# A change to a kernel

A Trainium2 kernel in raw Bass. Each change is traced through the code before it is run; then its result is given, and at the end why.

## The inputs

From the reference program:

~~~python
D_MODEL = 1024
BATCH = 1
SEQ = 256
DEPTH = 2
N_MIXERS = 4
ALPHA = (2 * DEPTH) ** 0.25
BETA = (8 * DEPTH) ** -0.25
LN_EPS = 1e-5
ML_HEADS = 4
ML_DV = D_MODEL // ML_HEADS
ML_DK = ML_DV // 2
ML_CHUNK = 64
ML_IN = 2 * ML_HEADS * ML_DK + 2 * D_MODEL + 4 * ML_HEADS
GLA_HEADS = 4
GLA_DK = D_MODEL // 2 // GLA_HEADS
GLA_DV = D_MODEL // GLA_HEADS
GLA_RANK = 16
GLA_TAU = 16.0
GLA_CHUNK = 32
GLA_IN = 2 * GLA_HEADS * GLA_DK + 2 * D_MODEL + 2 * GLA_RANK
LRU_WIDTH = D_MODEL
LRU_BLOCKS = 4
LRU_BW = LRU_WIDTH // LRU_BLOCKS
CONV_WIDTH = 4
LRU_C = 8.0
LRU_IN = 2 * LRU_WIDTH
MLA_HEADS = 8
MLA_NOPE = 128
MLA_ROPE = 64
MLA_DV = 128
MLA_Q_RANK = 384
MLA_KV_RANK = 256
MLA_IN = MLA_Q_RANK + MLA_KV_RANK + MLA_ROPE
ROPE_THETA = 10000.0
Q_BLOCK = 128
N_EXPERTS = 16
EXPERT_FF = 1024
CAPACITY_FACTOR = 2
N_MLSTM = (DEPTH - 0 + N_MIXERS - 1) // N_MIXERS
N_GLA = (DEPTH - 1 + N_MIXERS - 1) // N_MIXERS
N_LRU = (DEPTH - 2 + N_MIXERS - 1) // N_MIXERS
HEAD_DIM = 64
def setup_inputs(seed=0):
    out = dict(first_inputs(seed))
    for name, value in second_inputs(seed + 1).items():
        if name != "x":
            out[name + "_2"] = value
    for name, value in third_inputs(seed + 2).items():
        if name != "x":
            out[name + "_3"] = value
    return out
def setup_inputs(seed=0):
    import zlib
    import numpy as np
    out = dict(_drawn_inputs(seed))
    spreads = {}
    factors = {'mlstm_norm_g': 3.41,
     'gla_norm_g': 3.893,
     'l0_norm_g_2': 4.005,
     'l0_nsa_gate_b_2': 5.298,
     'l0_cmp_pe_k_2': 8.0,
     'mem_norm_g_2': 8.0,
     'pool_scale_3': 2.822,
     'c_w_in_3': 5.794,
     'c_w_out_3': 5.714,
     'rel_bias_3': 8.0,
     'final_norm_3': 2.789}
    for name, (base, spread) in spreads.items():
        noise = np.random.default_rng([zlib.crc32(name.encode()), seed]).standard_normal(out[name].shape)
        drawn = base * np.exp(spread * noise) if base else spread * noise
        out[name] = jnp.asarray(drawn.astype(out[name].dtype))
    for name, factor in factors.items():
        out[name] = (out[name] * factor).astype(out[name].dtype)
    return out
~~~

## The kernel

This version passes the check below. Parts that the changes do not touch are left out, as marked.

~~~python
import math
from contextlib import ExitStack, contextmanager
import numpy as np
import concourse.bass as bass
from concourse import mybir
F32 = mybir.dt.float32
F32R = mybir.dt.float32r
I32 = mybir.dt.int32
ALU = mybir.AluOpType
ACT = mybir.ActivationFunctionType
AX = mybir.AxisListType.X
P = 128
T = 256
TT = T // P
D = 1024
DC = D // P
# ... lines 17 to 19 left out
SLOTS = 12
# ... lines 21 to 35 left out
QUADS = E * CAP // P
EQ = P // CAP
HD = 64
# ... lines 39 to 96 left out
class Machine:
    def __init__(self, nc, ctx, consts):
        self.nc = nc
        self.ctx = ctx
# ... lines 101 to 119 left out
        self.xT_r = self.place("xT_halves", [P, DC, 2, T], F32R, self.at["xT"])
# ... lines 121 to 126 left out
        self.ps = ctx.enter_context(nc.psum_tensor("accumulators", [P, 8, BANK], F32))
        self.sets = [[ctx.enter_context(nc.semaphore(f"set{k}_{i}")) for i in range(SET)] for k in range(2)]
# ... lines 129 to 131 left out
        self.block = None
        self.entered = ctx.enter_context(nc.semaphore("stage_entered"))
        self.cleared = ctx.enter_context(nc.semaphore("set_cleared"))
# ... lines 135 to 137 left out
        self.slot_loaded = [ctx.enter_context(nc.semaphore(f"slot{i}_loaded")) for i in range(SLOTS)]
        self.used = ctx.enter_context(nc.semaphore("weights_used"))
        self.high_ready = ctx.enter_context(nc.semaphore("high_ready"))
        self.low_ready = ctx.enter_context(nc.semaphore("low_ready"))
        self.loads = [0] * SLOTS
        self.half_free = [[0, 0] for _ in range(SLOTS)]
        self.high_free = [0] * HIGHS
        self.use_count = 0
        self.units, self.pieces = [], []
# ... lines 147 to 152 stand in the diff
        self.norm_made = ctx.enter_context(nc.semaphore("norm_made"))
        self.norms = 0
        self.router = self.small[:, 228:228 + DC * CAP].rearrange("p (c e) -> p c e", c=DC)
        self.router_loaded = ctx.enter_context(nc.semaphore("router_loaded"))
        self.routers = 0
        self.router_zeroed = ctx.enter_context(nc.semaphore("router_zeroed"))
        self.compressor_loaded = ctx.enter_context(nc.semaphore("compressor_loaded"))
        self.columns_loaded = ctx.enter_context(nc.semaphore("columns_loaded"))
        self.columns, self.column_start = {}, 488
        self.column_rows = self.work[:, 5888:6144].rearrange("p (k n) -> p k n", k=2)
        self.gate_w_loaded = ctx.enter_context(nc.semaphore("gate_w_loaded"))
        self.gate_bias_loaded = ctx.enter_context(nc.semaphore("gate_bias_loaded"))
        self.constants_loaded = ctx.enter_context(nc.semaphore("constants_loaded"))
    def place(self, name, shape, dt=F32, offset=None):
        return self.nc.alloc_sbuf_tensor_at(name, shape, dt, offset=self.at[name] if offset is None else offset)
# ... lines 168 to 170 left out
        return v
    def add_unit(self, stream, u, parts, sizes):
# ... lines 173 to 179 stand in the diff
            q = min(range(HIGHS), key=lambda i: (self.high_free[i], i))
            home = RING + q // 2
            piece = Piece(len(self.pieces), stream, u, at, size, q, max(self.high_free[q], *self.half_free[home]))
# ... lines 183 to 187 left out
        if not sizes:
            self.use_count += 1
            if slot >= RING:
                for q in (2 * (slot - RING), 2 * (slot - RING) + 1):
                    after = max(after, self.high_free[q])
# ... lines 193 to 196 left out
    def add_pair(self, stream, u):
# ... lines 198 to 203 left out
        slot, after = 2 * pair, quarters(pair)
# ... lines 205 to 242 left out
    def highs(self, act, end):
        while self.highs_made < min(end, len(self.pieces)):
            p = self.pieces[self.highs_made]
            if p.start == 0:
                p.stream.wait_loaded(act, p.unit)
            if p.after > 0:
                act.wait_ge(self.used, p.after)
            act.copy(p.high(), p.raw()).then_inc(self.high_ready, 1)
            self.highs_made += 1
    def lows(self, dve, end):
        while self.lows_made < min(end, len(self.pieces)):
            p = self.pieces[self.lows_made]
            dve.wait_ge(self.high_ready, p.n + 1)
            dve.tensor_tensor(p.low(), p.raw(), p.high().bitcast(F32), ALU.subtract).then_inc(self.low_ready, 1)
            self.lows_made += 1
# ... lines 258 to 282 left out
        for _ in range(n):
# ... lines 284 to 299 left out
        entries, before = self.entries, self.stages - 1
# ... lines 301 to 325 left out
    def wait_xT(self, pe, c):
        if self.xT_made is not None:
            self.xT_made(pe, c)
            if c == DC - 1:
                if self.late is None:
                    pe.sem_inc(self.entered, 1)
                self.xT_made = None
class Piece:
    def __init__(self, n, stream, unit, start, size, buffer, after):
        self.n, self.stream, self.unit, self.start, self.size, self.buffer, self.after = n, stream, unit, start, size, buffer, after
    def raw(self):
        return self.stream.slot(self.unit)[:, self.start:self.start + self.size]
    def high(self):
        return self.stream.m.highs_r[:, self.buffer, 0:self.size]
    def low(self):
        return self.stream.m.ring_r[:, self.stream.slots[self.unit], self.start:self.start + self.size]
# ... lines 342 to 349 stand in the diff
            if u in extra:
                slot, full, end, pieces = m.add_extra(self, u)
            elif u < pairs:
                slot, full, end, pieces = m.add_pair(self, u)
            else:
                slot, full, end, pieces = m.add_unit(self, u, parts, sizes[u] if sizes else ())
# ... lines 356 to 360 left out
    def slot(self, u):
        if u < self.pairs:
            return self.m.ring[:, self.slots[u]:self.slots[u] + 2, :].rearrange("p k n -> p (k n)")
        return self.m.ring[:, self.slots[u], :]
# ... lines 365 to 368 left out
    def load(self, sp, u, part=None):
        if part is not None:
            (_, src), = self.parts[u]
# ... lines 372 to 379 stand in the diff
                if c < n:
                    return home[:, c * D:(c + 1) * D]
                c -= n
        return self.slot(u)[:, c * D:(c + 1) * D]
    def load_extra(self, sp, u):
        (_, src), = self.parts[u]
        c = 0
        for home, n in self.m.extra_homes(self.slots[u]):
            sp.dma_start(home, src[:, c * D:(c + n) * D]).then_inc(self.m.extra_loaded[self.slots[u]], 16)
# ... lines 389 to 391 left out
    def wait_loaded(self, eng, u):
        if u in self.extra:
# ... lines 394 to 399 stand in the diff
        eng.wait_ge(self.m.used, self.end[u])
    def piece(self, i):
        return self.pieces[0][0].n + i
    def last_piece(self):
        return self.pieces[-1][-1].n
# ... lines 405 to 411 stand in the diff
            width = sum(n for _, n in pieces)
            per = min(DC, SLOT // width // 4 * 4)
            step = per
            while step * width > PIECE:
# ... lines 416 to 420 left out
            for c in range(0, DC, per):
                at, parts = 0, []
                for col, n in pieces:
                    parts.append((lambda slot, at=at, n=n, per=per, width=width: slot[:, 0:per * width].rearrange("p (c n) -> p c n", c=per)[:, :, at:at + n],
                                  wv[:, c:c + per, col:col + n]))
# ... lines 426 to 432 stand in the diff
        p, width = self.at(u, c), self.widths[u]
        a = c % self.step[u] * width
        return p.high()[:, a:a + width], p.low()[:, a:a + width]
    def begin_chunk(self, eng, u, c):
        if c % self.step[u] == 0:
            self.at(u, c).wait(eng)
    def end_chunk(self, ins, u, c):
        if c % self.step[u] == self.step[u] - 1:
            ins.then_inc(self.m.used, 1)
    def wait_done(self, eng, u):
        self.wait_used(eng, self.first[u] + DC // self.per[u] - 1)
def rows_stream(m, w, rows):
    wv = w.rearrange("(c p) n -> p c n", p=P)
    units = [[(lambda slot: slot.rearrange("p (c n) -> p c n", c=2), wv[:, c:c + 2, :])] for c in range(0, rows // P, 2)]
# ... lines 447 to 449 left out
    units = [[(lambda slot: slot, w[q, a, e])] for q in range(QUADS) for w in ws for a in range(DC // 4) for e in range(EQ)][:-EQ]
    rows = wd.rearrange("(q e) (p c) n -> q c e p n", e=EQ, p=P)[QUADS - 1]
    ends = [[(lambda slot, k=k: slot[:, k * D:(k + 1) * D], rows[c, e + k]) for k in range(2)] for c in range(DC // 2, DC) for e in range(0, EQ, 2)]
    stream = Stream(m, units + ends, (), len(units), EXTRA)
# ... lines 454 to 458 left out
    units = [[(lambda slot: slot.rearrange("p (c n) -> p c n", c=DC), w[:, :, u * T:(u + 1) * T])] for u in range(D_FF // T) for w in ws]
    return Stream(m, units, [(PIECE, PIECE)] * len(units))
PASSES = ((0, 0), (0, 1), (1, 0))
def three(pe, out, left, right, start, stop, **kw):
    for i, (a, b) in enumerate(PASSES):
        last = pe.matmul(out, left[a], right[b], start=(start and i == 0), stop=(stop and i == 2), **kw)
    return last
def chain(eng, sem, start=0):
# ... lines 467 to 478 left out
    def __init__(self, m, scratch, gain=None, final=None, rows=None, out=None, eps=1e-6):
        self.m, self.gain, self.final, self.gain_rows, self.out, self.eps = m, gain, final, rows, out, eps
        self.diagonal = [scratch[:, t * P:(t + 1) * P] for t in range(TT)]
        self.sums = m.small[:, 0:8].rearrange("p (r t h) -> p r t h", r=2, t=TT)
        self.rstd = m.small[:, 8:12].rearrange("p (r t) -> p r t", r=2)
        self.warm = m.small[:, 12:13]
        self.together = 4
        self.rows_place = m.arena[:, ARENA - TT * D:].rearrange("p (t n) -> p t n", t=TT)
# ... lines 487 to 531 left out
        gain = self.m.columns[self.gain] if self.gain is not None else None
# ... lines 533 to 543 left out
        def root(r, t):
            roots[0] += 1
            act.wait_ge(s["mean_ready"], roots[0])
            f = self.rstd[:, r, t:t + 1]
            act.activation(f, f, ACT.Sqrt).then_inc(s["std_ready"], 1)
# ... lines 549 to 552 left out
        ahead = 0
# ... lines 554 to 573 left out
        gain = self.m.columns[self.gain] if self.gain is not None else None
# ... lines 575 to 586 left out
        def root(r, t):
            f = self.rstd[:, r, t:t + 1]
            dve.wait_ge(s["std_ready"], self.means)
            link(dve.reciprocal(f, f))
            return f
# ... lines 592 to 595 left out
            dve.tensor_scalar(self.diagonal[t], self.m.const("ident"), f, None, ALU.mult).then_inc(s["diagonal_ready"], 1)
# ... lines 597 to 646 left out
class LateTail(RmsTail):
    def __init__(self, m, scratch, gain, final=None, rows=None, eps=1e-6, rows_of=None, final_column=None):
        super().__init__(m, scratch, gain, final, None, None, eps)
        self.gain_rows, self.final_column, self.both_gains = rows, final_column, m.small[:, 13:13 + DC]
        self.factor, self.halved = m.small[:, 40:42], m.small[:, 42:44]
        self.rows_of = m.work[:, 2048:2304] if rows_of is None else rows_of
    def pair(self, c):
        bank = ((4, 5, 6, 7) if self.bank == 4 else (4, 5, 2, 3))[self.turn_of(c) % 4]
# ... lines 655 to 697 left out
        gain = self.m.columns[self.gain] if self.final is None else self.both_gains
# ... lines 699 to 729 left out
    def vector(self, dve, s, acc, add, last):
        gain = self.m.columns[self.gain] if self.final is None else self.both_gains
# ... lines 732 to 768 left out
        dve.wait_ge(s["std_ready"], 1 if self.final is None else 2)
        link(dve.reciprocal(self.factor, self.factor))
        for t in range(TT):
            dve.tensor_scalar(self.diagonal[t], self.m.const("ident"), self.factor[:, t:t + 1], None, ALU.mult).then_inc(s["diagonal_ready"], 1)
        link(dve.tensor_scalar(self.halved, self.factor, 0.5, None, ALU.mult))
def row_steps(m, pool, steps, norms, rows):
    pool.wait_ge(m.norm_made, 2 * norms)
# ... lines 776 to 779 left out
        pool.tensor_tensor(m.x[:, t, :], m.x[:, t, :], rows[:, 1, :], ALU.add).then_inc(steps, 1)
    pool.wait_ge(steps, 2 * TT)
# ... lines 782 to 787 stand in the diff
        self.mv = m.small[:, 24:28].rearrange("p (t k) -> p t k", t=TT)
        self.rstd, self.shift, self.warm = m.small[:, 28:30], m.small[:, 30:32], m.small[:, 32:33]
        self.then = None
# ... lines 791 to 808 left out
    def place(self, t, h):
        return self.m.ps[:, 2 * t + h, :]
# ... lines 811 to 813 left out
    def both(self, c):
        return self.m.ps[:, 4 + c // 2, c % 2 * T:c % 2 * T + T]
# ... lines 816 to 818 left out
    def route(self, pe, s):
# ... lines 820 to 828 left out
        for t in range(TT):
# ... lines 830 to 837 left out
            last.then_inc(s["parts"], 1)
        for t in range(TT):
            pe.wait_ge(s["parts_moved"], t + 1)
            pe.matmul(self.logit_sums(t), self.parts[:, t * P:(t + 1) * P], m.const("stack")[:, 0:E], start=True, stop=True).then_inc(s["logits"], 1)
    def turned_rows(self, t, c, n):
        bank, at = (4 + 2 * t + c // 4, c % 4) if (t, c // 2) != (1, 3) else (1, c % 2)
# ... lines 844 to 848 left out
    def tensor(self, pe, s):
        m = self.m
        ident = m.const("ident")
# ... lines 852 to 867 stand in the diff
        m = self.m
        def root(t):
            act.wait_ge(s["var_ready"], t + 1)
            act.activation(self.rstd[:, t:t + 1], self.rstd[:, t:t + 1], ACT.Sqrt).then_inc(s["std_ready"], 1)
# ... lines 872 to 875 left out
        if self.into == "router":
# ... lines 877 to 880 left out
            for t in range(TT):
                act.wait_ge(s["parts"], t + 1)
                act.copy(self.parts[:, t * P:(t + 1) * P], m.ps[:, 2 * t, 0:P]).then_inc(s["parts_moved"], 1)
            root(1)
# ... lines 885 to 903 stand in the diff
                shifted(c)
                if c in self.amid:
                    m.highs(act, self.then.piece(self.amid[c]))
# ... lines 907 to 936 left out
    def normed(self, dve, s, residual=None):
# ... lines 938 to 940 left out
        def piece(t, h):
            residual(t, h).then_inc(s["residual"], 1)
# ... lines 943 to 988 left out
        dve.tensor_scalar(self.half(1, 0), self.place(1, 0), self.mv[:, 1, 0:1], self.rstd[:, 1:2], ALU.subtract,
                          ALU.mult).then_inc(s["vector_normed"], 1)
        def rest(c):
            return dve.tensor_tensor(m.xT_r[:, c, 1, :], self.scratch[:, c, :], m.xT_r[:, c, 0, :].bitcast(F32), ALU.subtract)
# ... lines 993 to 999 stand in the diff
                    dve.tensor_copy(m.xT_r[:, c, 0, :], self.scratch[:, c, :]).then_inc(s["shifted"], 1)
                if c > 0:
                    dve.wait_ge(s["shifted"], c)
                    rest(c - 1).then_inc(s["vector_moved"], 1)
                    if c - 1 in self.amid:
                        m.lows(dve, self.then.piece(self.amid[c - 1]))
class Out:
    def __init__(self, m, stream, chunks, lhs, tail, bank=0, hidden=None):
        self.m, self.stream, self.chunks, self.lhs, self.tail, self.bank, self.hidden = m, stream, chunks, lhs, tail, bank, hidden
        tail.bank = (bank + 4) % 8
    def place(self, t, h):
        return self.m.ps[:, self.bank + 2 * t + h, :]
# ... lines 1012 to 1015 left out
    def product(self, pe, i, t, h, last=False):
# ... lines 1017 to 1019 left out
    def chunk(self, pe, i, order=(0, 1), before=None):
        self.begin(pe, i)
        for t in order:
            if before:
                before(i, t)
            for h in range(2):
                last = self.product(pe, i, t, h)
        last.then_inc(self.m.used, 1)
    def opening(self, pe, order, before):
        for i in range(2):
            self.begin(pe, i)
        for t in order:
            for i in range(2):
                before(i, t)
                for h in range(2):
                    last = self.product(pe, i, t, h)
                if t == order[-1]:
                    last.then_inc(self.m.used, 1)
# ... lines 1038 to 1066 left out
    def highs(self, act, i):
        self.m.highs(act, self.stream.piece(i))
    def lows(self, dve, i):
        self.m.lows(dve, self.stream.piece(i))
# ... lines 1071 to 1079 left out
    def __init__(self, m, stream, chunks, lhs, tail):
        self.m, self.stream, self.chunks, self.tail = m, stream, chunks, tail
        self.names = ["out_" + n for n in tail.names]
        self.out = Out(m, stream, chunks, lhs, tail)
# ... lines 1084 to 1135 left out
def mlstm(m, in_stream, out_stream, tail):
    GATES, Q, K, V, O = 0, 1, 2, 3, 5
# ... lines 1138 to 1153 left out
    ident, ones = m.const("ident"), m.const("ones")
    masks = m.cst[:, m.layout["neg_fwd"][0]:m.layout["neg_fwd"][0] + 4 * T].rearrange("p (d n) -> p d n", d=2)[:, :, 0:P]
    assert m.layout["neg_causal"][0] == m.layout["neg_fwd"][0] + 2 * T
    gain = m.columns["mlstm_norm_g"]
# ... lines 1158 to 1166 left out
    def turned(h, c):
        return m.ps[:, 4 + h, c * T:c * T + T]
    def chunk(i):
        return [m.work_r[:, (2 * i + k) * T:(2 * i + k + 1) * T] for k in range(2)]
    proj = Projection(m, in_stream, ("gates", "turned", "turned", "head_rows", "head_rows", "row_sigmoid", "row_sigmoid"),
                      {GATES: (G, gb), Q: q, K: keys, V: v_parts[0], V + 1: v_parts[1], O: o[0], O + 1: o[1]})
# ... lines 1173 to 1178 left out
    tail.early = True
# ... lines 1180 to 1261 left out
            def between(u, k):
                at = (u, k)
                if at == (2, 1):
                    gate_rows()
                if at == (3, 1):
                    gate_columns()
                if at == (3, 0):
                    vectors()
                if at in SUMS:
                    sums(SUMS.index(at) // 2, SUMS.index(at) % 2)
                if at in SCORES:
                    score(SCORES.index(at))
                if at == (6, 2):
                    turn(0)
# ... lines 1276 to 1310 left out
            def root(h):
                act.wait_ge(s["eps_added"], h + 1)
                act.activation(rstd[h], rstd[h], ACT.Sqrt).then_inc(s["std_ready"], 1)
# ... lines 1314 to 1482 left out
def moe(m, stream, layer, routed, tail, after_rows, under=None):
# ... lines 1484 to 1501 left out
    ident, ones = m.const("ident"), m.const("ones")
# ... lines 1503 to 1517 left out
    norms = m.norms
    tail.then = stream_after(m, stream)
# ... lines 1520 to 1522 left out
    with m.stage("moe", "max_ready", "exp_ready", "steps", "aff_ready", "aff_turned", "pos_ready", "pos_turned", "sel_ready", "selg_ready",
# ... lines 1524 to 1546 left out
        def _(pool):
# ... lines 1548 to 1557 left out
                diagonals(pool, m.norm_rows[:, k, :], after_gains[k])
            if under:
# ... lines 1560 to 1565 stand in the diff
        def _(pe):
            def gather(c, place, at):
                for t in range(TT):
                    last = pe.matmul(place, m.x_permuted[:, t, c, :], sel[:, t].rearrange("p e j -> p (e j)")[:, at], start=(t == 0), stop=(t == TT - 1))
# ... lines 1570 to 1599 left out
            def summed(q):
# ... lines 1601 to 1605 left out
                for t in range(TT):
                    for half in range(2):
                        place = m.ps[:, sums[t] + half, :] if q < QUADS - 1 else tail.place(t, half)
# ... lines 1609 to 1719 left out
        def _(act):
# ... lines 1721 to 1737 left out
            for q in range(QUADS):
# ... lines 1739 to 1750 left out
                if q == QUADS - 1:
                    tail.warm_root(act, s)
                    if tail.ahead:
                        m.highs(act, tail.then.piece(1))
                stream.wait_used(act, STEP * (3 * q + 3) - 1 if q < QUADS - 1 else stream.n - 1)
# ... lines 1756 to 1762 stand in the diff
        def _(dve):
            link = chain(dve, s["steps"])
# ... lines 1765 to 1814 left out
            for q in range(QUADS):
# ... lines 1816 to 1842 left out
                        under.moved(dve, s, 1)
                if q == QUADS - 1 and tail.ahead:
# ... lines 1845 to 1852 stand in the diff
def gla_gates(m):
    return m.arena[0:48, 7168:7680]
# ... lines 1855 to 1857 left out
def gla(m, in_stream, out_stream, tail):
    LOW, Q, K, V, Z = 0, 1, 2, 3, 5
# ... lines 1860 to 1874 left out
    ident, ones = m.const("ident"), m.const("ones")
    gain, bias = m.columns["gla_norm_g"], m.columns["gla_gate_b"]
# ... lines 1877 to 1883 left out
    def turned(h, c):
        return m.ps[:, 4 + h, c * T:c * T + T]
    def chunk(i):
        return [m.work_r[:, (2 * i + k) * T:(2 * i + k + 1) * T] for k in range(2)]
    out = m.ps[:, 7, :].rearrange("p (t n) -> p t n", t=TT)
    proj = Projection(m, in_stream, ("low_rank", "turned", "turned", "plain", "plain", "row_silu", "row_silu"),
                      {LOW: lowT, Q: q, K: keys, V: v[0], V + 1: v[1], Z: z[0], Z + 1: z[1]})
# ... lines 1891 to 1897 left out
    norms = m.norms
    joined = JoinedOut(m, out_stream, DC, lambda c, t: [x[:, t * P:(t + 1) * P] for x in chunk(c)], tail)
    experts = stream_after(m, out_stream)
    tail.early = True
    with m.stage("gla", *proj.names, *joined.names, "gate_w_scaled", "bias_ready", "gates_made", "sizes", "negatives", "exp_out", "ln_out", "steps", "sums_ready",
# ... lines 1903 to 1920 left out
        def _(pe):
# ... lines 1922 to 1961 left out
            def between(u, k):
                at = (u, k)
                if at == (1, 0):
                    for h in range(H):
                        gates(h)
                if at in SUMS:
                    answer(SUMS.index(at))
                if at in SCORES:
                    score(SCORES.index(at))
                if at == (6, 2):
                    turn(0)
            def moved(h):
                pe.wait_ge(s["vector_moved"], 2 * h + 2)
            def before(i, t):
# ... lines 1976 to 1979 left out
                if i == 2 and t == 0:
                    moved(1)
# ... lines 1982 to 1989 stand in the diff
                moved(3)
# ... lines 1991 to 1993 left out
        def _(act):
            def sizes(h):
# ... lines 1996 to 1998 left out
                for d in range(2):
                    act.activation(ab[h][:, d, :], raw_gate(h)[:, d, :], ACT.Abs, scale=GLA_TAU, bias=bias[:, d * H + h:d * H + h + 1]).then_inc(s["sizes"], 1)
            def exponential(h):
                act.wait_ge(s["sizes"], 2 * h + 2)
# ... lines 2003 to 2023 left out
            def root(h):
                act.wait_ge(s["eps_added"], h + 1)
                act.activation(rstd[h], rstd[h], ACT.Sqrt).then_inc(s["std_ready"], 1)
# ... lines 2027 to 2030 left out
            def between(u, k):
# ... lines 2032 to 2199 left out
        self.gain = m.columns["mem_norm_g"]
# ... lines 2201 to 2322 left out
class Projection:
# ... lines 2324 to 2326 left out
    def __init__(self, m, stream, kinds, places, cos=None, sin=None, tmp=None, half=(), late=None, homes=None):
        self.homes = homes or [2 * (u % 2) for u in range(len(kinds))]
        self.m, self.stream, self.kinds, self.places, self.late = m, stream, kinds, places, late
        self.cos, self.sin, self.tmp, self.half = cos, sin, tmp, half
        self.scalar_count = [sum((k in self.SCALAR) + (k in ("half_silu", "late_row_silu")) for k in kinds[:u + 1]) for u in range(len(kinds))]
        self.vector_count = [sum(k in self.VECTOR for k in kinds[:u + 1]) for u in range(len(kinds))]
        self.swap_count = [sum(k == "swapped" for k in kinds[:u + 1]) for u in range(len(kinds))]
        self.rotated_count = [sum(k in ("swapped", "paired") for k in kinds[:u + 1]) for u in range(len(kinds))]
    def width(self, u):
        return self.stream.widths[u]
    def banks(self, u):
        return self.m.ps[:, self.homes[u]:self.homes[u] + 2, :]
    def block(self, u, i):
        return self.m.ps[:, self.homes[u] + i // 2, i % 2 * T:i % 2 * T + T]
    def highs(self, act, u, k):
        self.m.highs(act, self.stream.at(u, 2 * k).n + 1 + LEAD)
    def lows(self, dve, u, k):
        self.m.lows(dve, self.stream.at(u, 2 * k).n + 1 + LEAD)
    def quarter(self, pe, s, u, k):
        m, stream = self.m, self.stream
        if k == 0 and self.homes[u] in self.homes[:u]:
# ... lines 2348 to 2375 stand in the diff
        for i in range(4):
            last = pe.matmul(self.block(u, i), m.const("swap"), self.places[u][:, i, :], start=True, stop=True)
            if i % 2 == 1:
                last.then_inc(s["swapped"], 1)
    def leave_scalar(self, act, s, u):
        kind, z = self.kinds[u], self.places[u]
        if kind in ("paired", "gates", "scaled", "late_index"):
# ... lines 2383 to 2394 left out
        banks = self.banks(u)
# ... lines 2396 to 2415 left out
        elif kind in ("row_silu", "row_sigmoid"):
# ... lines 2417 to 2421 left out
        z, banks = self.places[u], self.banks(u)
        rows = slice(0, HD) if (u, h) in self.half else slice(None)
        zz, turned, t = z[rows, 2 * h:2 * h + 2, :], banks[rows, h, :].rearrange("p (i t) -> p i t", i=2), self.tmp[rows, 0:2, :]
# ... lines 2425 to 2436 left out
        kind, z, banks = self.kinds[u], self.places[u], self.banks(u)
# ... lines 2438 to 2443 left out
        elif kind in ("late_half", "late_silu"):
# ... lines 2445 to 2477 left out
    def __init__(self, m, diagonal, rows_of, eps=1e-6):
        self.m, self.rows_of, self.eps = m, rows_of, eps
        self.diagonal = [diagonal[:, t * P:(t + 1) * P] for t in range(TT)]
        self.factor, self.sums = m.small[:, 300:302], m.small[:, 302:306].rearrange("p (t h) -> p t h", t=TT)
# ... lines 2482 to 2496 left out
            dve.tensor_scalar(self.diagonal[t], self.m.const("ident"), self.factor[:, t:t + 1], None, ALU.mult).then_inc(s["row_diagonal"], 1)
# ... lines 2498 to 2507 left out
    def __init__(self, q, k, v, rows, gate, high, low, causal=True, out=((6, 384), (7, 384)), own=None, compressed=None):
        self.q, self.k, self.v, self.rows, self.gate, self.high, self.low = q, k, v, rows, gate, high, low
        self.causal, self.out, self.own, self.compressed = causal, out, own, compressed
# ... lines 2511 to 2521 left out
    def __init__(self, m, units, L, PT, compressed_scores=None, compressed_turned=None, scale=HD ** -0.5):
        self.m, self.units, self.L, self.PT, self.scale = m, units, L, PT, scale
        self.flat, self.ct = compressed_scores, compressed_turned
        self.cs = [x.rearrange("p (t s) -> p t s", t=TT)[:, :, 0:NCMP] for x in compressed_scores or ()]
        self.least = [m.small[:, 24 * p:24 * p + 6] for p in range(2)]
        self.sums = [m.small[:, 24 * p + 6:24 * p + 12] for p in range(2)]
        self.exps, self.limited, self.weighed = [0], [0], [0]
        for u in units:
            self.exps.append(self.exps[-1] + (6 if u.compressed else 4))
            self.limited.append(self.limited[-1] + (5 if u.compressed else 4 if u.causal else 1))
            self.weighed.append(self.weighed[-1] + (5 if u.compressed else 4))
# ... lines 2533 to 2599 left out
        first = 0 if u.compressed else 2
# ... lines 2601 to 2613 left out
        ident = m.const("ident")
# ... lines 2615 to 2652 left out
        (bank, col), (other, _) = u.out
# ... lines 2654 to 2678 left out
    for k, kind in enumerate(("k", "v")):
# ... lines 2680 to 2684 left out
EVEN_UNITS = [[(c, HD) for c in (512, 640, 576, 704)] + [(768, 128), (1024, 128)], [(256 * g + HD * i, HD) for i in range(4) for g in range(2)], [(896, 128), (1152, 128), (1280, 24)],
              [(1304, 512)], [(2328, 512)], [(1816, 512)], [(2840, 512)], [(3352, 512)], [(3864, 512)]]
# ... lines 2687 to 2697 left out
    proj = Projection(m, in_stream, ("swapped", "swapped", "late_plain", "late_silu", "swapped", "swapped", "late_plain", "late_silu", "late_half"), places,
                      cos=cos, sin=sin, tmp=m.cst[:, 512:1024].rearrange("p (i t) -> p i t", i=2), half=((NK, 0),), late=late, homes=(0, 2, 4, 0, 2, 0, 2, 0, 2))
# ... lines 2700 to 2706 left out
    ident = m.const("ident")
    gates = nv[:, :, 256:280]
# ... lines 2709 to 2713 left out
    units = []
# ... lines 2715 to 2720 left out
    both = [slice(0, HD), slice(HD, P)]
# ... lines 2722 to 2730 left out
    first = 4
# ... lines 2732 to 2817 left out
            def chunk(c):
                pe.wait_ge(s["low"], of_chunk(c))
                out.chunk(pe, c, (0, 1), banks_free)
# ... lines 2821 to 3395 left out
            def chunk(i):
                if i < C:
                    pe.wait_ge(s["pool_low"], i + 1)
                else:
                    pe.wait_ge(s["conv_low"], i - C + 1)
                out.chunk(pe, i)
# ... lines 3402 to 3523 left out
HEADS = 16
# ... lines 3525 to 3527 left out
    def __init__(self, m, units, L, PT, bias, left_out, tiles):
        super().__init__(m, units, L, PT)
        self.bias, self.left_out, self.tiles = bias, left_out, tiles
# ... lines 3531 to 3563 left out
def selected_attention(m, in_stream, out_stream, tiles, tail):
    QI, INDEX, K, Q, V = 0, 1, (2, 5), (3, 6), (4, 7)
# ... lines 3566 to 3675 left out
            def chunk(c):
                pe.wait_ge(s["gated"], c + 1)
                out.chunk(pe, c, (0, 1), banks_free)
# ... lines 3679 to 3822 left out
def third_block(m, q, a, rows, tiles, out):
    scratch = m.work[:, 4096:4352]
# ... lines 3825 to 3843 left out
def columns(a):
# ... lines 3845 to 3850 left out
def permuted_columns(a):
    return [(f"{k}p_{layer}", a[k][layer, 0]) for k in ("ln_g", "ln_b") for layer in range(DEPTH)]
def streams(m, a):
    ColumnStream(m, a["mlstm_w_in"][0], MLSTM_UNITS)
    rows_stream(m, a["mlstm_w_out"][0], D)
    expert_stream(m, a["moe_w_gate"][0], a["moe_w_up"][0], a["moe_w_down"][0])
# ... lines 3857 to 3863 stand in the diff
    for layer in range(DEPTH):
        ffn_stream(m, a["ffn1_w_gate_3"][layer], a["ffn1_w_up_3"][layer])
        rows_stream(m, a["ffn1_w_down_3"][layer], D_FF)
        if layer == 0:
# ... lines 3868 to 3874 left out
def begin(m, x, gate_b):
# ... lines 3876 to 3878 left out
    def place(k, t, c):
        return m.xT_r[:, c:c + 2, k, t * P:(t + 1) * P]
    with m.stage("begin", "first_rows", "last_rows", "ident_loaded", "turned", "high_moved", "low_moved", "ones_made") as (block, s):
# ... lines 3882 to 3908 left out
        def _(act):
            for t in range(TT):
                for c in range(0, DC, 2):
                    act.wait_ge(s["turned"], (DC * t + c) // 2 + 1)
                    act.copy(place(0, t, c), pair(t, c)).then_inc(s["high_moved"], 1)
# ... lines 3914 to 3916 left out
        def _(dve):
            dve.memset(m.work[:, 0:P], 1.0).then_inc(s["ones_made"], 1)
            for t in range(TT):
                for c in range(0, DC, 2):
                    dve.wait_ge(s["high_moved"], (DC * t + c) // 2 + 1)
                    dve.tensor_tensor(place(1, t, c), pair(t, c), place(0, t, c).bitcast(F32), ALU.subtract).then_inc(s["low_moved"], 1)
# ... lines 3923 to 3925 left out
def layers(m, a, rows, tiles, out):
    q = iter(m.queue)
    under = MemoryUnder(m, a, rows, tiles)
    for layer in range(DEPTH):
        norms = [(a["ln_g"][layer, i], a["ln_b"][layer, i]) for i in range(2)]
        tail = LnTail(m, layer, 0, norms[0] + (a["moe_router"][layer],), "router")
        if layer == 0:
# ... lines 3933 to 3939 stand in the diff
    second_block(m, q, a, under)
    third_block(m, q, a, rows, tiles, out)
def program(nc, a, consts, out, rows, tiles):
    with ExitStack() as ctx:
# ... lines 3944 to 3949 left out
def kernel(**inputs):
# ... lines 3951 to 3962 left out
    consts = nc.dram_tensor("constants_dram", table.shape, F32, kind="ExternalInput").ap()
    out = nc.dram_tensor("out_dram", (1, T, D), F32, kind="ExternalOutput").ap()
    rows = nc.dram_tensor("bias_rows", (HEADS, 2 * T), F32, kind="Internal").ap()
    tiles = nc.dram_tensor("bias_tiles", (HEADS, TT, P, T), F32, kind="Internal").ap()
# ... lines 3967 to 3969 left out
~~~

## The check

Each version is built for the chip and then run in the instruction-level simulator with its race detector on. The run must end, and the outputs must be finite and agree with the reference within bounds. A version can fail by a data race, a semaphore race, a deadlock, NaN or inf, wrong values, a read of memory that it has not written, or a refusal by the build. The simulator fills memory that was never written with NaN and refuses most reads of bytes that still belong to an earlier tile.

## Change 1, to the kernel above

~~~diff
--- before.py
+++ after.py
@@ -147,6 +147,7 @@
         self.issued = self.highs_made = self.lows_made = 0
         self.queue = []
         self.extra_loaded = [ctx.enter_context(nc.semaphore(f"extra{k}_loaded")) for k in range(len(EXTRA))]
+        self.share_loaded = [ctx.enter_context(nc.semaphore(f"share{k}_loaded")) for k in range(2)]
         self.extras = 0
         self.bias_stored = ctx.enter_context(nc.semaphore("bias_stored"))
         self.norm_rows = self.arena[:, 9216:11264].rearrange("p (k n) -> p k n", k=2)
@@ -173,7 +174,7 @@
         slots = range(RING) if sizes else range(SLOTS)
         slot = min(slots, key=lambda i: (max(self.half_free[i]), i))
         after = max(self.half_free[slot])
-        self.loads[slot] += 16 * len(parts)
+        self.loads[slot] += 16 * len(parts[0::2 if u < stream.shared else 1])
         pieces = []
         at = 0
         for size in sizes:
@@ -342,8 +343,9 @@
     def wait(self, eng):
         eng.wait_ge(self.stream.m.low_ready, self.n + 1)
 class Stream:
-    def __init__(self, m, units, sizes=(), pairs=0, extra=()):
+    def __init__(self, m, units, sizes=(), pairs=0, extra=(), shared=0):
         self.pairs, self.extra = pairs, extra
+        self.shared = shared
         self.m, self.parts, self.n, self.begin = m, units, len(units), m.use_count
         self.slots, self.full, self.end, self.pieces, self.halved = [], [], [], [], {}
         for u, parts in enumerate(units):
@@ -372,8 +374,15 @@
             a, b = part
             sp.dma_start(self.slot(u)[:, a * D:b * D], src[:, a * D:b * D]).then_inc(self.m.slot_loaded[self.slots[u] + a // 2], 16)
             return
-        for place, src in self.parts[u]:
+        for place, src in self.parts[u][0::2 if u < self.shared else 1]:
             sp.dma_start(place(self.slot(u)), src).then_inc(self.m.slot_loaded[self.slots[u]], 16)
+    def load_share(self, pool):
+        for stream, u, after, _ in self.m.units:
+            if stream is self and u < self.shared:
+                if after > 0:
+                    pool.wait_ge(self.m.used, after)
+                for place, src in self.parts[u][1::2]:
+                    pool.dma_start(place(self.slot(u)), src).then_inc(self.m.share_loaded[u], 16)
     def part(self, u, c):
         if u in self.extra:
             for home, n in self.m.extra_homes(self.slots[u]):
@@ -394,6 +403,8 @@
             eng.wait_ge(self.m.extra_loaded[self.slots[u]], self.full[u])
         else:
             eng.wait_ge(self.m.slot_loaded[self.slots[u]], self.full[u])
+            if u < self.shared:
+                eng.wait_ge(self.m.share_loaded[u], 16 * len(self.parts[u][1::2]))
             if u in self.halved:
                 eng.wait_ge(self.m.slot_loaded[self.slots[u] + 1], self.halved[u])
     def wait_used(self, eng, u):
@@ -405,7 +416,7 @@
 def stream_after(m, stream):
     return m.queue[m.queue.index(stream) + 1]
 class ColumnStream(Stream):
-    def __init__(self, m, w, columns):
+    def __init__(self, m, w, columns, shared=0):
         units, sizes, self.first, self.per, self.step, self.widths = [], [], [], [], [], []
         wv = w.rearrange("(c p) n -> p c n", p=P)
         for pieces in columns:
@@ -426,7 +437,7 @@
                     at += n
                 units.append(parts)
                 sizes.append([step * width] * (per // step))
-        super().__init__(m, units, sizes)
+        super().__init__(m, units, sizes, shared=shared)
     def at(self, u, c):
         return self.pieces[self.first[u] + c // self.per[u]][c % self.per[u] // self.step[u]]
     def chunk(self, u, c):
@@ -782,6 +793,7 @@
 class LnTail:
     def __init__(self, m, layer, i, norm, into, scratch=None, eps=1e-5, gain=None, amid=(), ahead=0):
         self.gain, self.amid, self.ahead = gain, dict(amid), ahead
+        self.early_pieces = 2 if ahead else 1
         self.m, self.norm, self.into, self.scratch, self.eps = m, norm, into, scratch, eps
         self.g, self.b = (m.columns[f"{k}_{layer}{i}"] for k in ("ln_g", "ln_b"))
         self.stats = m.small[:, 0:24].rearrange("p (t h k) -> p t h k", t=TT, h=2)
@@ -852,16 +864,16 @@
         if self.into == "router":
             self.route(pe, s)
             return
-        for t in range(TT):
-            for c in range(DC):
-                if c % 4 == 0:
-                    if t == 1 and c == 0:
-                        pe.wait_ge(s["vector_normed"], 1)
-                    else:
-                        pe.wait_ge(s["scalar_normed"], 2 * t + c // 4 + 1 - t)
-                last = pe.transpose(self.both(c)[:, t * P:(t + 1) * P], m.x[:, t, c * P:(c + 1) * P], ident)
-                if c % 2 == 1 and t == 1:
-                    last.then_inc(s["turned"], 1)
+        for h in range(2):
+            for t in range(TT):
+                if (t, h) == (1, 0):
+                    pe.wait_ge(s["vector_normed"], 1)
+                else:
+                    pe.wait_ge(s["scalar_normed"], h + t + 1)
+                for c in range(4 * h, 4 * h + 4):
+                    last = pe.transpose(self.both(c)[:, t * P:(t + 1) * P], m.x[:, t, c * P:(c + 1) * P], ident)
+                    if c % 2 == 1 and t == 1:
+                        last.then_inc(s["turned"], 1)
     def warm_root(self, act, s):
         act.activation(self.warm, self.m.const("ones")[:, 0:1], ACT.Sqrt).then_inc(s["warmed"], 1)
     def scalar(self, act, s):
@@ -885,19 +897,17 @@
             act.activation(self.warm, m.const("ones")[:, 0:1], ACT.Exp).then_inc(s["warmed"], 1)
             act.wait_ge(s["warmed"], 2)
             return
+        m.highs(act, self.then.piece(self.early_pieces))
         root(0)
-        if self.amid:
-            m.highs(act, self.then.piece(1))
         normed(0, 0)
+        root(1)
         normed(0, 1)
-        root(1)
         normed(1, 1)
         def shifted(c):
             act.wait_ge(s["turned"], c // 2 + 1)
             act.activation(self.scratch[:, c, :], self.both(c), ACT.Identity, scale=self.g[:, c:c + 1],
                            bias=self.b[:, c:c + 1]).then_inc(s["scalar_moved"], 1)
         if self.into == "mixer":
-            m.highs(act, self.then.piece(1))
             if self.gain is not None:
                 act.wait_ge(s["gains_made"], 2)
             for c in range(DC):
@@ -993,7 +1003,7 @@
         if self.into == "mixer":
             m.xT_made = lambda pe, c: pe.wait_ge(s["vector_moved"], c + 1)
         if self.into == "mixer":
-            m.lows(dve, self.then.piece(1))
+            m.lows(dve, self.then.piece(self.early_pieces))
             for c in range(DC + 1):
                 if c < DC:
                     dve.wait_ge(s["scalar_moved"], c + 1)
@@ -1560,6 +1570,7 @@
                 pool.wait_ge(s["passed_on"], 1)
                 pool.wait_ge(s["tables_made"], 4)
                 pool.wait_ge(s["bias_lines"], 1)
+                stream_after(m, stream).load_share(pool)
                 pool.wait_ge(s["scalar_normed"], 3)
                 load_compressor(m, under.a, pool)
         @block.tensor
@@ -1756,7 +1767,6 @@
                 if q > 0:
                     act.wait_ge(s["summed"], 4 * q)
                 act.copy(out[:, 0:BANK], down[:, 0:BANK]).then_inc(s["scalar_half"], 1)
-            m.highs(act, tail.then.piece(tail.ahead))
             tail.scalar(act, s)
             m.highs(act, stream_after(m, stream).piece(2))
         @block.vector
@@ -1845,8 +1855,6 @@
                     m.lows(dve, tail.then.piece(1))
                 stream.wait_used(dve, STEP * (3 * q + 3) - 1 if q < QUADS - 1 else stream.n - 1)
                 dve.tensor_copy(out[:, BANK:2 * BANK], down[:, BANK:2 * BANK]).then_inc(s["vector_half"], 1)
-            if tail.ahead:
-                m.lows(dve, tail.then.piece(2))
             tail.normed(dve, s)
             m.lows(dve, stream_after(m, stream).piece(2))
 GLA_UNITS = (((3072, 32), (3088, 16)),) + tuple(((c, 512),) for c in range(0, 3072, 512))
@@ -1982,8 +1990,11 @@
                     turn(1)
                 if i == 4 and t == 0:
                     moved(2)
-            for u in range(n):
-                for k in range(4):
+            proj.opening(pe)
+            proj.quarter(pe, s, Q, 1)
+            between(Q, 0)
+            for u in range(Q, n):
+                for k in range(2 if u == Q else 0, 4):
                     proj.quarter(pe, s, u, k)
                     between(u, k)
             def ready():
@@ -2348,28 +2359,36 @@
             before = max(i for i in range(u) if self.homes[i] == self.homes[u])
             pe.wait_ge(s["scalar_freed"], self.scalar_count[before])
             pe.wait_ge(s["vector_freed"], self.vector_count[before])
-        kind = self.kinds[u]
         for c in (2 * k, 2 * k + 1):
-            stream.begin_chunk(pe, u, c)
-            if u == 0:
-                m.wait_xT(pe, c)
-            first, last_one = c == 0, c == DC - 1
-            w = stream.chunk(u, c)
-            x = [m.xT_r[:, c, k, :] for k in range(2)]
-            def turned(i):
-                return three(pe, self.block(u, i), [y[:, i * P:(i + 1) * P] for y in w], x, first and i % 2 == 0, last_one, skip_group_check=True)
-            def plain(t, out, a, n, alone=True):
-                return three(pe, out, [y[:, t * P:(t + 1) * P] for y in x], [y[:, a:a + n] for y in w], first and (alone or t == 0), last_one,
-                             skip_group_check=True)
-            if kind in ("plain", "row_silu", "row_sigmoid", "head_rows", "late_plain", "late_row_silu"):
-                for t in range(TT):
-                    last = plain(t, self.banks(u)[:, t, 0:self.width(u)], 0, self.width(u))
-            elif kind in ("gates", "low_rank", "late_index"):
-                last = three(pe, self.banks(u)[0:self.width(u), 0, 0:T], w, x, first, last_one)
-            else:
-                for i in range(4):
-                    last = turned(i)
-            stream.end_chunk(last, u, c)
+            stream.end_chunk(self.chunk(pe, u, c), u, c)
+    def chunk(self, pe, u, c):
+        m, stream, kind = self.m, self.stream, self.kinds[u]
+        stream.begin_chunk(pe, u, c)
+        if u == 0:
+            m.wait_xT(pe, c)
+        first, last_one = c == 0, c == DC - 1
+        w = stream.chunk(u, c)
+        x = [m.xT_r[:, c, k, :] for k in range(2)]
+        def turned(i):
+            return three(pe, self.block(u, i), [y[:, i * P:(i + 1) * P] for y in w], x, first and i % 2 == 0, last_one, skip_group_check=True)
+        def plain(t, out, a, n, alone=True):
+            return three(pe, out, [y[:, t * P:(t + 1) * P] for y in x], [y[:, a:a + n] for y in w], first and (alone or t == 0), last_one,
+                         skip_group_check=True)
+        if kind in ("plain", "row_silu", "row_sigmoid", "head_rows", "late_plain", "late_row_silu"):
+            for t in range(TT):
+                last = plain(t, self.banks(u)[:, t, 0:self.width(u)], 0, self.width(u))
+        elif kind in ("gates", "low_rank", "late_index"):
+            last = three(pe, self.banks(u)[0:self.width(u), 0, 0:T], w, x, first, last_one)
+        else:
+            for i in range(4):
+                last = turned(i)
+        return last
+    def opening(self, pe):
+        for c in range(DC):
+            last = self.chunk(pe, 0, c)
+            if c < 2:
+                self.chunk(pe, 1, c)
+        last.then_inc(self.m.used, 2)
     def swap(self, pe, s, u):
         m = self.m
         pe.wait_ge(s["raw"], self.swap_count[u])
@@ -3857,7 +3876,7 @@
     ColumnStream(m, a["gla_w_in"][0], GLA_UNITS)
     rows_stream(m, a["gla_w_out"][0], D)
     expert_stream(m, a["moe_w_gate"][1], a["moe_w_up"][1], a["moe_w_down"][1])
-    ColumnStream(m, a["l0_w_in_2"], EVEN_UNITS)
+    ColumnStream(m, a["l0_w_in_2"], EVEN_UNITS, 2)
     rows_stream(m, a["l0_w_out_2"], 1280)
     ColumnStream(m, a["l1_w_in_2"], ODD_UNITS)
     rows_stream(m, a["l1_w_out_2"], 2304)
@@ -3933,7 +3952,7 @@
             mlstm(m, next(q), next(q), tail)
         else:
             gla(m, next(q), next(q), tail)
-        after = LnTail(m, layer, 1, norms[1], "mixer", gain=None if layer == 0 else "l0_norm_g", amid=() if layer == 0 else ((2, 2), (4, 3), (7, 4)), ahead=3 if layer == 0 else 0, scratch=
+        after = LnTail(m, layer, 1, norms[1], "mixer", gain=None if layer == 0 else "l0_norm_g", amid=((5, 3),) if layer == 0 else ((2, 2), (4, 3), (7, 4)), ahead=layer == 0, scratch=
                        (m.work[:, 0:2048] if layer == 0 else m.arena[:, 2048:4096]).rearrange("p (c n) -> p c n", c=DC))
         moe(m, next(q), layer, tail, after, (lambda sp: load_gla_gates(m, sp, a["gla_gate_w"][0])) if layer == 0 else (lambda sp: None),
             under if layer == 1 else None)
~~~

### Trace

1. Hunks in order.
 - Machine: two new semaphores, `share_loaded[0..1]`.
 - `add_unit`: `loads[slot]` counts only `parts[0::2]` for units below `shared`.
 - `Stream`: new field `shared`; `load` issues `parts[0::2]`; `load_share` issues `parts[1::2]` on Pool; `wait_loaded` waits on both.
 - `ColumnStream`: passes `shared` on.
 - LnTail: `early_pieces` is 2 or 1; transposes reordered into banks 4 to 7; ACT high pieces come first, and `root(1)` comes before `normed(0, 1)`; `lows` uses `early_pieces`.
 - moe: `load_share(pool)` added; `highs`/`lows` before the tail removed.
 - gla PE: `opening`, then quarter (Q, 1), then `between(Q, 0)`.
 - Projection: `chunk` split out; `opening` increments `used` by 2.
 - `streams`: `l0_w_in_2` has `shared=2`. `layers`: amid `((5, 3),)` and `ahead=True` for layer 0.

2. Counts of the shared load. EVEN_UNITS[0] has six column pieces of widths 64, 64, 64, 64, 128, 128, total 512. The row streams put two chunks of D in a slot, so a slot holds 2048 floats and `per` is 4. Column unit 0 is therefore stream units 0 and 1, each with six parts. SP issues parts 0, 2, 4, which is +48 on `slot_loaded`; `add_unit` adds 16 * 3 = 48. Pool issues parts 1, 3, 5, which is +48 on `share_loaded[u]`, and the wait is 16 * 3 = 48. Is `shared` set before `add_unit` reads it? Yes: `self.shared = shared` stands above the loop. The wait asks for the sum of all three DMAs, so the Trainium skill's DMA warning about a partial count shared by two transfers in flight does not bite.

3. Can Pool overwrite a slot still in use? `load_share` waits `used >= after` with the recorded value of that unit, and `after = max(self.half_free[slot])` covers the slot's previous readers on PE. The SP and Pool parts go to disjoint columns `at:at + n`. ACT reads raw bytes only after `wait_loaded`, at `p.start == 0`, and later pieces of that unit follow on ACT. The low piece on DVE follows `high_ready`. The append to `m.units` that would show the four-field tuple is left out. `load_share` is called once, in the moe stage with `under`, whose next stream is `l0_w_in_2`; the order in `streams` confirms that.

4. Can the Pool load close a cycle? ACT now begins the layer 1 tail with `highs(piece(1))`, which needs `share_loaded[0]` at 48. Pool issues that load after `passed_on`, `tables_made` 4 and `bias_lines` 1, and before `scalar_normed` 3. Placed after the `scalar_normed` wait it would have deadlocked; placed before, it does not. The `used` target is met by expert matmuls, all ahead of the tail on PE. The producers of the three earlier semaphores are left out; nothing printed places them behind the tail.

5. Transpose order. ACT norms (0,0), (0,1), (1,1), giving `scalar_normed` 1, 2, 3; DVE norms (1,0). The new waits are: h=0,t=0: 1; h=0,t=1: vector 1; h=1,t=0: 0+1+1=2; h=1,t=1: 3. Each matches the half it reads, since chunks 4h to 4h+3 are columns of half h. `turned` increments at c=1, 3 under h=0 and at 5, 7 under h=1, so `c // 2 + 1` still names the pair.
 Do PE and ACT meet in one bank? `both(c)` is bank 4 + c//2. After `turned` 1, bank 4 is finished for both t, and PE goes on in bank 5. At `turned` 2 bank 5 is finished and PE takes 6 and 7. No collision.

6. `root(1)` before `normed(0, 1)`. It needs `var_ready` 2. The DVE lines between the residual pieces and `half(1, 0)` are left out; a printed dependence of that variance on `scalar_normed` does not exist. It writes `rstd[:, 1:2]`, disjoint from column 0 used by `normed(0, ...)`. The increments of `std_ready` keep their order on ACT.

7. High and low pieces in layer 0. At the last quad, ACT and DVE make piece 0. The tail makes piece 1 at its start, with lows in `normed`. At c=5 ACT makes piece 2 after `shifted(5)` and goes on to `shifted(6)`. DVE at c=6 waits `scalar_moved` 7, copies, does `rest(5)`, then makes low 2 with `high_ready` already given. Can piece 2 wait for a use that only the opening gives? The old code made highs up to `piece(tail.ahead)` = piece(3) before the tail and so before any gla matmul; its `after` is hence within the uses finished by then. The closing `piece(2)` calls are no-ops.

8. Opening, used counts. GLA unit 0 has width 48: `per` = 8, one piece of 384, one increment. Q has width 512: `per` 4; `ffn_stream` fills a 2048-float slot with two PIECEs, so PIECE is 1024 and `step` is 2. Q's first piece is chunks 0 and 1 exactly. Skipped `end_chunk` calls: one for unit 0 at c=7, one for Q at c=1. `last.then_inc(self.m.used, 2)` replaces both. `last` is the chunk 7 matmul of unit 0, after both Q chunks; the TensorE page states that matmuls complete in program order, so the count 2 covers all. Is an increment of 2 on a compute instruction legal? The Trainium skill's overview says compute semaphores increment by 1 among its constraints. It gives the rule without an encoding check, and DMA completion takes 16; no printed line has a matmul increment of 2. This stays a small risk of refusal.

9. Opening, trips. c=0: `begin_chunk` waits low piece 0, `wait_xT(0)`, low-rank matmul to bank 0 with start, then Q chunk 0 waits low piece 1 and writes banks 2 and 3. c=1: `wait_xT(1)` and the matmuls to the same banks, without the start and the low piece waits. c=4: only unit 0. c=7: stop in bank 0, `entered` incremented once as before. Q's matmul reads xT chunk c after `vector_moved >= c + 1`, which unit 0 waited for on the same queue.
 Are banks 2 and 3 free? They are `place(1, 0)` and `place(1, 1)`, last read by `normed`, and PE has passed `vector_normed` 1 and `scalar_normed` 3 before any gla matmul. ACT then reads banks 4 to 7 only. The low-rank accumulation in bank 0 and Q's starts in 2 and 3 are in different zero regions, so no has_written bit is cleared under an open group.

10. After opening: `quarter(Q, 1)` covers chunks 2 and 3 and needs piece 2, made in the tail, so PE does not wait for the gla ACT stream. Then `between(Q, 0)` runs `gates`, which needs the low-rank result moved out; that waits `used` for unit 0, satisfied by the +2. The loop resumes with k=2 for Q. `between(Q, 1)` and `between(0, k)` are dropped. Do these hold scores or sums? The SUMS and SCORES lists are left out; answers and scores need gates, first made at (1, 0), and keys, which come at unit 2, so neither belongs at unit 0 or (1, 1).

11. Split `chunk`: `quarter` keeps the home test for k=0. Opening omits it for Q, whose home 2 is not in `homes[:1] = [0]`. `return last` serves all three kinds.

12. Weighing. No printed line shows a race or a missing count. The riskiest new access is Pool's DMA into the ring slot; `pool.wait_ge(self.m.used, after)` guards it and `share_loaded` at 48 guards its reader. The next is the early Q matmul in banks 2 and 3, closed by the transposes' waits. Residual risks are Pool's three earlier waits feeding back on ACT's tail, and the +2 increment. The forecast is a pass.

Verdict before the run: it passes the check (chance of passing: 77 in 100).

### Result

The version passed the check. It also gave the right result on a Trainium2 chip.

## Why change 1 passed

A near version failed with a data race:

~~~text
PsumBankConflict: PSUM bank conflict (core 0): Activation READ(accumulators) and the earlier PE WRITE(accumulators) both use PSUM bank 4, partitions 0-31, and nothing orders them: the earlier instruction is PE instruction #1545 and engine Activation is only synchronized with PE instructions through #1544.
Prior Instruction I-2881 :  PE Matmult out=[dt.float32@accumulators_set+2432:[[4096, 128], [1, 128]]] in=[dt.float32@constants_60_set:[[2211, 128], [1, 128]], dt.float32@x_59_set+1152:[[2048, 128], [1, 128]]] start_tensor_calc=True stop_tensor_calc=True is_transpose=True tile_size=(128, 128) tile_position=(0, 0)  update:S[set0_33]++1
[cut]
~~~

From that version to this one (the hunks that bear on the fault; 8 others are left out):

~~~diff
--- before.py
+++ after.py
@@ -869,5 +873,5 @@
                 for c in range(4 * h, 4 * h + 4):
                     last = pe.transpose(self.both(c)[:, t * P:(t + 1) * P], m.x[:, t, c * P:(c + 1) * P], ident)
-                    if t == 1:
+                    if c % 2 == 1 and t == 1:
                         last.then_inc(s["turned"], 1)
     def warm_root(self, act, s):
@@ -901,5 +905,5 @@
         normed(1, 1)
         def shifted(c):
-            act.wait_ge(s["turned"], c + 1)
+            act.wait_ge(s["turned"], c // 2 + 1)
             act.activation(self.scratch[:, c, :], self.both(c), ACT.Identity, scale=self.g[:, c:c + 1],
                            bias=self.b[:, c:c + 1]).then_inc(s["scalar_moved"], 1)
~~~

The easiest place to break was the reordered transposes. `both(c)` puts chunks 2j and 2j+1 into one bank, 4 + j. ACT reads that bank in `shifted(c)` while PE is still transposing. The PSUM page says no two engines may touch one bank and quadrant at once, even in different columns.

Here `if c % 2 == 1 and t == 1:` raises `turned` only after the last of the bank's four transposes. `act.wait_ge(s["turned"], c // 2 + 1)` waits for that count. At `turned` 1 PE has left bank 4 for bank 5, and the same holds for each later bank.

The near version incremented at every c with t == 1 and waited `c + 1`. `shifted(0)` then passed after the transpose of chunk 0, while chunk 1's second transpose still wrote bank 4. The message names that write: output offset 2432 is 2048 + 384, which is bank 4, columns 384 to 511. Its input offset 1152 is t = 1, c = 1. ACT was synchronized only through PE #1544, one instruction short of #1545. The reader is likely the activation of `shifted(0)`, since the ACT instruction is not printed.

The near diff also moves Pool's increments from `slot_loaded` to `share_loaded`. This message does not bear on that.

The trace in hindsight. The forecast was right. Step 5 decided it: it places `both(c)` in bank 4 + c//2 and shows that `turned` 1 comes after bank 4 is finished for both t, which is exactly what the near version broke. Step 12 ranks Pool's DMA as the riskiest access instead; the one failure on record is in step 5's place. The result settles step 8's doubt: the `+2` on a matmul builds and runs. It also settles step 4's doubt that Pool's three earlier waits might feed back on the tail. Steps 3, 4, 6 and 10 leaned on left-out lines: the `m.units` entries, the producers of Pool's waits, the DVE statistics, and the gate and score lists.

To carry over. When PE transposes are reordered or their increments changed while another engine evacuates them, check that each count comes after the last PE write into that whole bank, not only after the columns to be read.
